# A change to a kernel

A Trainium2 kernel in Tile. Each change is traced through the code before it is run; then its result is given, and at the end why.

## The inputs

From the reference program:

~~~python
D_MODEL = 2048
BATCH = 1
SEQ = 256
DEPTH = 2
N_MIXERS = 2
N_CONV_LAYERS = (DEPTH + 1) // 2
N_GLA_LAYERS = DEPTH // 2
CONV_WIDTH = 31
GLA_HEADS = 4
GLA_DK = D_MODEL // 2
GLA_DV = D_MODEL
GLA_HEAD_K = GLA_DK // GLA_HEADS
GLA_HEAD_V = GLA_DV // GLA_HEADS
GLA_GATE_RANK = 16
GLA_GATE_TAU = 16.0
GLA_CHUNK = 64
GLA_IN_WIDTH = 2 * GLA_DK + 2 * GLA_DV + GLA_GATE_RANK
D_FF = -(-8 * D_MODEL // (3 * 256)) * 256
N_MOD = 6
EPS = 1e-6
kernel_name = "hybrid_conformerconv_gla_sandwich_adaln"
_drawn_inputs = setup_inputs
def setup_inputs(seed: int = 0) -> dict:
    key = jax.random.key(seed)
    ks = iter(jax.random.split(key, 32))
    D = D_MODEL
    def nrm(shape, scale):
        return jax.random.normal(next(ks), shape, jnp.float32) * scale
    def gain(shape):
        return 1.0 + nrm(shape, 0.02)
    return {
        "x": nrm((BATCH, SEQ, D), 1.0),
        "c": nrm((BATCH, D), 1.0),
        "w_ada": nrm((DEPTH, D, N_MOD * D), D ** -0.5),
        "b_ada": nrm((DEPTH, N_MOD * D), 0.02),
        "pre_mix_g": gain((DEPTH, D)),
        "post_mix_g": gain((DEPTH, D)),
        "pre_ffn_g": gain((DEPTH, D)),
        "post_ffn_g": gain((DEPTH, D)),
        "conv_w_pw1": nrm((N_CONV_LAYERS, D, 2 * D), D ** -0.5),
        "conv_b_pw1": nrm((N_CONV_LAYERS, 2 * D), 0.02),
        "conv_w_dw": nrm((N_CONV_LAYERS, CONV_WIDTH, D), CONV_WIDTH ** -0.5),
        "conv_b_dw": nrm((N_CONV_LAYERS, D), 0.02),
        "conv_ln_g": gain((N_CONV_LAYERS, D)),
        "conv_ln_b": nrm((N_CONV_LAYERS, D), 0.02),
        "conv_w_pw2": nrm((N_CONV_LAYERS, D, D), D ** -0.5),
        "conv_b_pw2": nrm((N_CONV_LAYERS, D), 0.02),
        "gla_w_in": nrm((N_GLA_LAYERS, D, GLA_IN_WIDTH), D ** -0.5),
        "gla_w_gate_up": nrm((N_GLA_LAYERS, GLA_GATE_RANK, GLA_DK), GLA_GATE_RANK ** -0.5),
        "gla_b_gate": nrm((N_GLA_LAYERS, GLA_DK), 0.02),
        "gla_norm_g": gain((N_GLA_LAYERS, GLA_DV)),
        "gla_w_out": nrm((N_GLA_LAYERS, GLA_DV, D), GLA_DV ** -0.5),
        "ffn_w_in": nrm((DEPTH, D, 2 * D_FF), D ** -0.5),
        "ffn_w_out": nrm((DEPTH, D_FF, D), D_FF ** -0.5),
    }
def setup_inputs(seed=0):
    import zlib
    import numpy as np
    out = dict(_drawn_inputs(seed))
    spreads = {}
    factors = {'post_mix_g': 3.116,
     'post_ffn_g': 3.977,
     'conv_b_pw1': 4.207,
     'conv_ln_g': 3.003,
     'gla_b_gate': 8.0,
     'gla_norm_g': 179.471,
     'conv_ln_b': 4.084,
     'conv_b_pw2': 2.7}
    for name, (base, spread) in spreads.items():
        noise = np.random.default_rng([zlib.crc32(name.encode()), seed]).standard_normal(out[name].shape)
        drawn = base * np.exp(spread * noise) if base else spread * noise
        out[name] = __import__('jax').numpy.asarray(drawn.astype(out[name].dtype))
    for name, factor in factors.items():
        out[name] = (out[name] * factor).astype(out[name].dtype)
    return out
~~~

## The kernel

This version passes the check below. Lines that stand in the diff are not repeated here, as marked.

~~~python
from contextlib import ExitStack
import concourse.bass as bass
import concourse.tile as tile
from concourse import mybir
from concourse._compat import with_exitstack
F32 = mybir.dt.float32
F32R = mybir.dt.float32r
I8 = mybir.dt.int8
AF = mybir.ActivationFunctionType
ALU = mybir.AluOpType
PSUM = bass.MemoryType.PSUM
P = 128
D = 2048
KD = D // P
T = 256
FF = 5632
KF = FF // P
KH = KF // 2
WIDTH = 31
PAD = WIDTH - 1
HEADS = 4
DK = 1024
KK = DK // P
RANK = 16
EPS = 1e-6
# ... lines 26 to 32 stand in the diff
PW1_OBS = [ob for i in range(KD) for ob in (i, KD + i)]
AQK_OBS = [2 * KK] + [ob for h in range(HEADS) for ob in (2 * h, 2 * h + 1, KK + 2 * h, KK + 2 * h + 1)]
def ffn_in_obs(half):
# ... lines 36 to 42 stand in the diff
    "wo": block_order(list(range(KD)), KD, 0),
}
for _l in range(2):
    ORDERS[f"in{_l}0"] = block_order(ffn_in_obs(0), KD, GROUP)
    ORDERS[f"in{_l}1"] = block_order(ffn_in_obs(1), KD, 0)
    for _h in range(2):
        ORDERS[f"out{_l}{_h}"] = block_order(list(range(KD)), KH, 0)
def spread(main, extra):
    out, done = [], 0
    for i, m in enumerate(main):
        out.append(m)
        want = (i + 1) * len(extra) // len(main)
        out.extend(extra[done:want])
        done = want
    return out
def tile_order():
    def w(name):
# ... lines 60 to 77 stand in the diff
NCOLS = _at
@with_exitstack
def trunk(ctx: ExitStack, tc: tile.TileContext, a: dict, out: bass.AP):
    nc = tc.nc
    const = ctx.enter_context(tc.tile_pool(name="const", bufs=1))
    rawp = ctx.enter_context(tc.tile_pool(name="rawp", bufs=5))
    hip = ctx.enter_context(tc.tile_pool(name="hip", bufs=4))
    lop = ctx.enter_context(tc.tile_pool(name="lop", bufs=4))
    tmp = ctx.enter_context(tc.tile_pool(name="tmp", bufs=2))
    ps = ctx.enter_context(tc.tile_pool(name="ps", bufs=4, space=PSUM))
# ... lines 88 to 101 stand in the diff
        return par[:, COLS[name][0] + i : COLS[name][0] + i + n]
    ones = const.tile([P, P], F32, tag="ones", name="ones")
    nc.vector.memset(ones, 1.0)
    mean_w = const.tile([P, P], F32, tag="mean_w", name="mean_w")
    nc.vector.memset(mean_w, 1.0 / D)
    inv_d = mean_w[:, 0:1]
    inv_e = const.tile([P, 1], F32, tag="inv_e", name="inv_e")
    nc.vector.memset(inv_e, HEADS / D)
    mhalf = const.tile([P, 2], F32, tag="mhalf", name="mhalf")
    nc.vector.memset(mhalf, -0.5)
    mod = const.tile([P, 2 * 6 * KD], F32, tag="mod", name="mod")
    der = const.tile([P, 8, KD], F32, tag="der", name="der")
# ... lines 114 to 153 stand in the diff
            lo = lop.tile([P, HALF * P], F32R, tag="lo", name=f"lo{state['emitted']}")
            nc.scalar.copy(hi, part)
            eng.tensor_tensor(out=lo, in0=part, in1=hi.bitcast(F32), op=ALU.subtract)
            halves[state["emitted"]] = (hi, lo)
            state["emitted"] += 1
    def pump(upto):
        while state["emitted"] <= upto and state["next"] < len(order):
            pump_one()
    def next_half():
# ... lines 163 to 168 stand in the diff
        for idx, (ob, k) in enumerate(ORDERS[name]):
            if idx % HALF == 0:
                w_hi, w_lo = next_half()
            if ob not in live:
                live[ob] = [ps.tile([P, 512], F32, tag="mm", name=f"{name}_{ob}")[:, :T], 0]
            acc, n = live[ob]
            s = slice((idx % HALF) * P, (idx % HALF + 1) * P)
            x_hi, x_lo = act(k)
            nc.tensor.matmul(acc, w_hi[:, s], x_hi, start=n == 0, stop=False)
            nc.tensor.matmul(acc, w_hi[:, s], x_lo, start=False, stop=False)
            nc.tensor.matmul(acc, w_lo[:, s], x_hi, start=False, stop=n == kts - 1)
            live[ob][1] = n + 1
            if n == kts - 1:
                live.pop(ob)
                on_done(ob, acc)
                if step is not None:
                    step()
    def h_act(k):
        return h_hi[:, k, :], h_lo[:, k, :]
    def sum_sq(ssp, sq, w, first, last):
        for t in range(2):
            nc.tensor.matmul(
                ssp[:, t : t + 1], sq[:, t * P : (t + 1) * P], w,
                start=first and t == 0, stop=last, skip_group_check=True,
# ... lines 193 to 254 stand in the diff
            nc.vector.memset(u[:, :PAD], 0.0)
        mean = ps2.tile([P, 512], F32, tag="rb", name="mean")[:, :T]
        first = {}
        def conv_done(ob, acc):
            if ob < KD:
                first[ob] = acc
                return
            b = ob - KD
            xa = first.pop(b)
            sg = cv.tile([P, T], F32, tag="sg", name=f"sg{b}", bufs=2)
            nc.scalar.activation(out=sg, in_=acc, func=AF.Sigmoid, bias=col("conv_b_pw1", ob))
            u = up[b % 3]
            nc.vector.scalar_tensor_tensor(
                out=u[:, PAD:], in0=xa, scalar=col("conv_b_pw1", b), in1=sg, op0=ALU.add, op1=ALU.mult
# ... lines 269 to 275 stand in the diff
                        out=o, in0=u[:, w : w + T], scalar1=cw, scalar2=col("conv_b_dw", b), op0=ALU.mult, op1=ALU.add
                    )
                elif w == 1:
                    nc.vector.tensor_scalar(out=o, in0=u[:, w : w + T], scalar1=cw, scalar2=None, op0=ALU.mult)
                else:
# ... lines 281 to 287 stand in the diff
        product("pw1", KD, h_act, conv_done)
        ssl = new_ss("ssl")
        for k in range(KD):
            nc.vector.tensor_tensor(out=uc[:, k, :], in0=uc[:, k, :], in1=mean, op=ALU.subtract)
            sq = new_sq(f"l_sq{k}")
            nc.scalar.square(sq, uc[:, k, :])
# ... lines 294 to 330 stand in the diff
                    i = ob - KF
                    g = gates.pop(i)
# ... lines 333 to 357 stand in the diff
        nc.vector.memset(sc0, 0.0)
        nc.vector.memset(sc1, 0.0)
        vt = y.rearrange("p (t k) n -> p t (k n)", t=2)
        with tc.tile_pool(name="scores", bufs=1) as sp:
            wgu = sp.tile([RANK, DK], F32, tag="wgu", name="wgu")
            nc.sync.dma_start(out=wgu, in_=a["wgu"])
            at = sp.tile([P, T], F32, tag="at", name="at")
            bc = sp.tile([P, KK, T], F32, tag="bc", name="bc")
            gm = y[:, :KK, :]
            keep = sp.tile([P, T], F32, tag="keep", name="keep")
            nc.vector.memset(keep, 1.0)
            work = []
            def gates():
                nc.scalar.preload_act_table_set("natural_log_exp_and_others")
                for j in range(KK):
                    z = ps2.tile([P, 512], F32, tag="acc", name=f"z{j}", bufs=2)[:, :T]
                    nc.tensor.matmul(z, wgu[:, j * P : (j + 1) * P], at[:RANK, :], start=True, stop=True)
                    bg = col("gla_b_gate", j)
                    nc.scalar.activation(out=bc[:, j, :], in_=z, func=AF.Abs, bias=bg)
                    nc.vector.tensor_scalar(
                        out=gm[:, j, :], in0=z, scalar1=bg, scalar2=0.0, op0=ALU.add, op1=ALU.min
                    )
                nc.scalar.activation(out=bc, in_=bc, func=AF.Exp, scale=-1.0)
                nc.scalar.activation(out=bc, in_=bc, func=AF.Ln, bias=1.0)
                nc.vector.tensor_tensor(out=gm, in0=gm, in1=bc, op=ALU.subtract)
                for j in range(KK):
                    nc.vector.tensor_tensor_scan(
                        out=bc[:, j, :], data0=keep, data1=gm[:, j, :], initial=0.0, op0=ALU.mult, op1=ALU.add
                    )
            qk = {}
            def level(h, s):
                q, k = qk[h]
                n = 2 * T // (2 * s)
                src = bc[:, 2 * h : 2 * h + 2, :].rearrange("p k (m s) -> p (k m) s", s=2 * s)
                e = sp.tile([P, 2, T], F32, tag="e", name=f"e{h}_{s}", bufs=3)
                ev = e.rearrange("p k (m s) -> p (k m) s", s=2 * s)
                nc.vector.tensor_tensor(
                    out=ev, in0=src, in1=src[:, :, s - 1 : s].to_broadcast([P, n, 2 * s]), op=ALU.subtract
                )
                for w, sgn, m in ((slice(0, s), -1.0, k), (slice(s, 2 * s), 1.0, q)):
                    nc.scalar.activation(out=ev[:, :, w], in_=ev[:, :, w], func=AF.Exp, scale=sgn / 16.0)
                    mv = m.rearrange("p k (m s) -> p (k m) s", s=2 * s)
                    nc.vector.tensor_tensor(out=ev[:, :, w], in0=ev[:, :, w], in1=mv[:, :, w], op=ALU.mult)
                sps = ps2.tile([P, 512], F32, tag="acc", name=f"s{h}_{s}", bufs=2)
                if s == P:
                    for j in range(2):
                        nc.tensor.matmul(sps[:, :P], e[:, j, :P], e[:, j, P:], start=j == 0, stop=j == 1)
                    nc.scalar.copy(sc0[:, h, P:], sps[:, :P])
                    return
                merge(h, sps, e, e, {64: 0, 32: 1, 16: 2, 8: 3, 4: 4, 2: 5, 1: 6}[s])
            def merge(h, sps, lhs, rhs, m):
                for t in range(2):
                    c = slice(t * P, (t + 1) * P)
                    for j in range(2):
                        nc.tensor.matmul(sps[:, c], lhs[:, j, c], rhs[:, j, c], start=j == 0, stop=j == 1)
                nc.vector.copy_predicated(sc0[:, h, :P], masks[:, m, :], sps[:, :P])
                nc.vector.copy_predicated(sc1[:, h, :], masks[:, m, :], sps[:, P:T])
            def diagonal(h):
                q, k = qk[h]
                sps = ps2.tile([P, 512], F32, tag="acc", name=f"s{h}_0", bufs=2)
                merge(h, sps, k, q, 7)
            def aqk_done(ob, acc):
                if ob == 2 * KK:
                    nc.scalar.copy(at[:RANK, :], acc[:RANK, :])
                    gates()
                    return
                h = (ob % KK) // 2
                if h not in qk:
                    qk[h] = [
                        sp.tile([P, 2, T], F32, tag=tag, name=f"{tag}{h}", bufs=HEADS) for tag in ("q", "k")
                    ]
                which = ob // KK
                nc.scalar.activation(
                    out=qk[h][which][:, ob % 2, :], in_=acc, func=AF.Copy, scale=1.0 if which else 0.0625
                )
                if which and ob % 2:
                    work.extend((h, s) for s in (128, 64, 32, 16, 8, 4, 2, 1, 0))
            def step(n=1):
                for _ in range(n):
                    if work:
                        h, s = work.pop(0)
                        if s:
                            level(h, s)
                        else:
                            diagonal(h)
            product("aqk", KD, h_act, aqk_done, step)
            accs = {}
            for idx, (ob, k) in enumerate(ORDERS["v"]):
                if idx % HALF == 0:
                    w_hi, w_lo = next_half()
                if ob % 4:
                    continue
                g = ob // 4
                if k == 0:
                    accs = [ps.tile([P, 512], F32, tag="mm", name=f"v{g}_{t}") for t in range(2)]
                s = slice((idx % HALF) * P, (idx % HALF + 4) * P)
                for t in range(2):
                    c = slice(t * P, (t + 1) * P)
                    nc.tensor.matmul(accs[t], h_hi[:, k, c], w_hi[:, s], start=k == 0, stop=False)
                    nc.tensor.matmul(accs[t], h_hi[:, k, c], w_lo[:, s], start=False, stop=False)
                    nc.tensor.matmul(accs[t], h_lo[:, k, c], w_hi[:, s], start=False, stop=k == KD - 1)
                if k == KD - 1:
                    for t in range(2):
                        nc.scalar.copy(vt[:, t, g * 512 : (g + 1) * 512], accs[t])
                if k % 2:
                    step()
            step(len(work))
        with tc.tile_pool(name="og", bufs=1) as op:
            o_hi = op.tile([P, KD, T], F32R, tag="o_hi", name="o_hi")
            o_lo = op.tile([P, KD, T], F32R, tag="o_lo", name="o_lo")
# ... lines 468 to 474 stand in the diff
                    nc.tensor.matmul(po, vt[:, 0, e], sc0[:, h, :], start=True, stop=False)
# ... lines 476 to 510 stand in the diff
    from concourse.bass_utils import run_bass_kernel_spmd
    f = {k: np.asarray(v) for k, v in inputs.items()}
    def tiles(w, name):
        seq = np.array(ORDERS[name])
        k, n = w.shape
        blocks = w.reshape(k // P, P, n // P, P)[seq[:, 1], :, seq[:, 0], :]
        t = blocks.reshape(len(seq) // TILE, TILE, P, P).transpose(0, 2, 1, 3)
        return np.ascontiguousarray(t).reshape(len(seq) // TILE, P, TILE * P)
    def columns(v):
        return v.reshape(-1, P).T
# ... lines 521 to 534 stand in the diff
        m[:, n, :] = (i > j) & ((i // (2 * s)) == (j // (2 * s))) & ((i // s) != (j // s))
    m[:, 7, :] = i == j
    arr["masks"] = m
    arr["ident"] = np.eye(P, dtype=np.float32)
    arr["pw1"] = tiles(f["conv_w_pw1"][0], "pw1")
    arr["pw2"] = tiles(f["conv_w_pw2"][0], "pw2")
    w_in = f["gla_w_in"][0]
    aqk = np.zeros((D, 2 * DK + P), w_in.dtype)
    aqk[:, : 2 * DK] = w_in[:, : 2 * DK]
    aqk[:, 2 * DK : 2 * DK + RANK] = w_in[:, 2 * DK + 2 * D :]
    arr["aqk"] = tiles(aqk, "aqk")
    arr["v"] = tiles(w_in[:, 2 * DK : 2 * DK + D], "v")
    arr["r"] = tiles(w_in[:, 2 * DK + D : 2 * DK + 2 * D], "r")
    arr["wo"] = tiles(f["gla_w_out"][0], "wo")
    arr["wgu"] = np.ascontiguousarray(f["gla_w_gate_up"][0])
    for l in range(2):
        for h in range(2):
            arr[f"in{l}{h}"] = tiles(f["ffn_w_in"][l], f"in{l}{h}")
            arr[f"out{l}{h}"] = tiles(f["ffn_w_out"][l][h * KH * P : (h + 1) * KH * P], f"out{l}{h}")
    nc = bacc.Bacc("TRN2", target_bir_lowering=False, num_devices=1)
    arrays, aps = {}, {}
    for name, v in arr.items():
        arrays[f"in_{name}_dram"] = v
        aps[name] = nc.dram_tensor(f"in_{name}_dram", v.shape, mybir.dt.from_np(v.dtype), kind="ExternalInput").ap()
    out = nc.dram_tensor("out_0_dram", (P, KD, T), F32, kind="ExternalOutput").ap()
    with tile.TileContext(nc) as tc:
        trunk(tc, aps, out)
    res = run_bass_kernel_spmd(nc, [arrays], core_ids=[0])
    got = np.asarray(res.results[0]["out_0_dram"])
    return np.ascontiguousarray(got.transpose(2, 1, 0).reshape(1, T, D))
~~~

## The check

Each version is built for the chip and then run in the instruction-level simulator with its race detector on. The run must end, and the outputs must be finite and agree with the reference within bounds. A version can fail by a data race, a semaphore race, a deadlock, NaN or inf, wrong values, a read of memory that it has not written, or a refusal by the build. The simulator fills memory that was never written with NaN and refuses most reads of bytes that still belong to an earlier tile. Tile gives a tile its slot at its first write; tiles of one tag take their slots in the order in which the code first writes them, while other ready work may be reordered; a deadlock over slots is found when the kernel is built.

## Change 1, to the kernel above

~~~diff
--- before.py
+++ after.py
@@ -26,7 +26,9 @@
 GROUP = 4
 TILE = 16
 HALF = 8
+POOL_TILES = 4
 SH1, SC1, GT1, SH2, SC2, GT2 = range(6)
+PE_CHUNKS = (GT1, SC2, SH2)
 def block_order(obs, kt, group):
     head, rest = obs[:group], obs[group:]
     return [(ob, k) for k in range(kt) for ob in head] + [(ob, k) for ob in rest for k in range(kt)]
@@ -36,7 +38,7 @@
     return [ob for i in range(half * KH, (half + 1) * KH) for ob in (i, KF + i)]
 ORDERS = {
     "pw1": block_order(PW1_OBS, KD, GROUP),
-    "pw2": block_order(list(range(KD)), KD, 0),
+    "pw2": block_order(list(range(KD)), KD, GROUP),
     "aqk": block_order(AQK_OBS, KD, GROUP),
     "v": [(4 * g + j, k) for g in range(4) for k in range(KD) for j in range(4)],
     "r": block_order(list(range(KD)), KD, 0),
@@ -60,18 +62,28 @@
         return [("w", name, i) for i in range(len(ORDERS[name]) // TILE)]
     def ada(layer, *chunks):
         return [("ada", layer, c * KD + i) for c in chunks for i in range(KD)]
-    order = ada(0, SC1, SH1) + w("pw1") + ada(0, GT1) + w("pw2") + ada(0, SC2, SH2)
-    order += spread(w("in00") + w("out00") + w("in01") + w("out01"), ada(0, GT2) + ada(1, SC1, SH1, GT1))
+    def adap(*chunks):
+        return [("adap", PE_CHUNKS.index(c), k) for c in chunks for k in range(KD)]
+    pw1, pw2 = w("pw1"), w("pw2")
+    late = adap(*PE_CHUNKS)
+    order = ada(0, SC1)
+    order[2:2] = [("par", 0, 0)]
+    order[4:4] = [("x", 0, 0)]
+    order += spread(ada(0, SH1), pw1[:GROUP])
+    order += spread(pw1[GROUP:], late[:28]) + late[28:36]
+    order += spread(pw2, late[36:])
+    ffn0 = w("in00") + w("out00") + w("in01") + w("out01")
+    order += spread(ffn0, ada(0, GT2) + ada(1, SC1, SH1, GT1) + [("masks", 0, 0)])
     order += w("aqk") + w("v")
     order += spread(w("r") + w("wo"), ada(1, SC2, SH2))
-    order += spread(w("in10") + w("out10") + w("in11") + w("out11"), ada(1, GT2))
+    order += spread(w("in10") + w("out10") + w("in11"), ada(1, GT2)) + w("out11")
     return order
 COLS = {}
 _at = 0
 for _name, _n in [
     ("pre_mix_g", 2 * KD), ("post_mix_g", 2 * KD), ("pre_ffn_g", 2 * KD), ("post_ffn_g", 2 * KD),
     ("conv_b_pw1", 2 * KD), ("conv_b_dw", KD), ("conv_ln_g", KD), ("conv_ln_b", KD), ("conv_b_pw2", KD),
-    ("gla_norm_g", KD), ("gla_b_gate", KK), ("b_ada", 2 * 6 * KD), ("conv_w_dw", KD * WIDTH),
+    ("gla_norm_g", KD), ("gla_b_gate", KK), ("b_ada", 2 * 6 * KD),
 ]:
     COLS[_name] = (_at, _n)
     _at += _n
@@ -88,14 +100,15 @@
     ps2 = ctx.enter_context(tc.tile_pool(name="ps2", bufs=1, space=PSUM))
     cb = const.tile([P, D], F32, tag="cb", name="cb")
     nc.sync.dma_start(out=cb, in_=a["c"].to_broadcast([P, D]))
-    x = const.tile([P, KD, T], F32, tag="x", name="x")
-    nc.sync.dma_start(out=x, in_=a["x"])
-    par = const.tile([P, NCOLS], F32, tag="par", name="par")
-    nc.sync.dma_start(out=par, in_=a["par"])
-    masks = const.tile([P, 8, P], I8, tag="masks", name="masks")
+    cc = const.tile([P, KD], F32, tag="cc", name="cc")
+    nc.sync.dma_start(out=cc, in_=a["ccol"])
     ident = const.tile([P, P], F32, tag="ident", name="ident")
     nc.sync.dma_start(out=ident, in_=a["ident"])
+    x = const.tile([P, KD, T], F32, tag="x", name="x")
+    par = const.tile([P, NCOLS], F32, tag="par", name="par")
+    masks = const.tile([P, 8, P], I8, tag="masks", name="masks")
     nc.scalar.activation(out=cb, in_=cb, func=AF.Silu)
+    nc.scalar.activation(out=cc, in_=cc, func=AF.Silu)
     def col(name, i):
         return par[:, COLS[name][0] + i : COLS[name][0] + i + 1]
     def cols(name, i, n):
@@ -114,40 +127,98 @@
     h_hi = const.tile([P, KD, T], F32R, tag="h_hi", name="h_hi")
     h_lo = const.tile([P, KD, T], F32R, tag="h_lo", name="h_lo")
     y = const.tile([P, KD, T], F32, tag="y", name="y")
-    masks_f = y[:, :4, :].rearrange("p k t -> p (k t)").rearrange("p (m n) -> p m n", m=8)
-    nc.sync.dma_start(out=masks_f, in_=a["masks"])
-    nc.vector.tensor_copy(masks, masks_f)
+    s_y = const.tile([P, T], F32, tag="s_y", name="s_y")
+    s_z = const.tile([P, T], F32, tag="s_z", name="s_z")
+    s_xz = const.tile([P, T], F32, tag="s_xz", name="s_xz")
+    s_xx = const.tile([P, T], F32, tag="s_xx", name="s_xx")
     order = tile_order()
     ahead = 3
     state = {"next": 0, "emitted": 0, "used": 0}
     halves = {}
+    waiting = []
     def modcol(layer, n, k=1):
         at = layer * 6 * KD + n
         return mod[:, at : at + k]
-    def gained(layer, chunk, name):
-        kind = {SC1: 0, GT1: 1, SC2: 2, GT2: 3}[chunk]
-        return der[:, layer * 4 + kind, :], cols(name, layer * KD, KD)
+    def chunk_done(layer, chunk):
+        m = modcol(layer, chunk * KD, KD)
+        kinds = {SC1: (0, "pre_mix_g"), GT1: (1, "post_mix_g"), SC2: (2, "pre_ffn_g"), GT2: (3, "post_ffn_g")}
+        if chunk in kinds:
+            kind, g = kinds[chunk]
+            nc.vector.scalar_tensor_tensor(
+                out=der[:, layer * 4 + kind, :], in0=m, scalar=1.0 if kind in (0, 2) else 0.0,
+                in1=cols(g, layer * KD, KD), op0=ALU.add, op1=ALU.mult,
+            )
+    rows = {}
+    def ada_rows(raw, n, k):
+        if k == 0:
+            rows[n] = ps2.tile([P, 512], F32, tag="ss", name=f"ada{n}")
+        for j in range(4):
+            nc.tensor.matmul(
+                rows[n][32 * j : 32 * j + 1, :], cc[:, k : k + 1], raw[:, j * 512 : (j + 1) * 512],
+                start=k == 0, stop=k == KD - 1,
+            )
+        if k < KD - 1:
+            return
+        got = rows.pop(n)
+        flat = rawp.tile([P, TILE * P], F32, tag="raw", name=f"flat{n}")
+        for j in range(4):
+            r = slice(32 * j, 32 * j + 1)
+            if j % 2:
+                nc.vector.tensor_copy(flat[:1, j * 512 : (j + 1) * 512], got[r, :])
+            else:
+                nc.scalar.copy(flat[:1, j * 512 : (j + 1) * 512], got[r, :])
+        pc = ps2.tile([P, 512], F32, tag="ss", name=f"adac{n}")
+        for b in range(KD):
+            nc.tensor.matmul(
+                pc[:, b : b + 1], flat[:1, b * P : (b + 1) * P], ones[:1, 0:1],
+                start=True, stop=True,
+            )
+        chunk = PE_CHUNKS[n]
+        nc.vector.tensor_tensor(
+            out=modcol(0, chunk * KD, KD), in0=pc[:, :KD], in1=cols("b_ada", chunk * KD, KD), op=ALU.add
+        )
+        chunk_done(0, chunk)
+    def run_waiting(upto):
+        while waiting and waiting[0][0] <= upto:
+            waiting.pop(0)[1]()
     def pump_one():
         kind, name, i = order[state["next"]]
         state["next"] += 1
+        if kind == "x":
+            nc.sync.dma_start(out=x, in_=a["x"])
+            return
+        if kind == "par":
+            nc.sync.dma_start(out=par, in_=a["par"])
+            return
         raw = rawp.tile([P, TILE * P], F32, tag="raw", name=f"raw{state['next']}")
+        if kind == "masks":
+            mv = raw[:, : 8 * P].rearrange("p (m n) -> p m n", m=8)
+            nc.sync.dma_start(out=mv, in_=a["masks"])
+            nc.vector.tensor_copy(masks, mv)
+            return
+        if kind == "adap":
+            nc.sync.dma_start(out=raw, in_=a["w_ada_d"][name, i])
+            waiting.append((state["emitted"], lambda: ada_rows(raw, name, i)))
+            return
         if kind == "ada":
             nc.sync.dma_start(out=raw, in_=a["w_ada"][name, i])
             nc.vector.scalar_tensor_tensor(
                 out=raw, in0=raw, scalar=1.0, in1=cb, op0=ALU.mult, op1=ALU.mult, accum_out=modcol(name, i)
             )
-            if i % KD == KD - 1:
-                chunk = i // KD
-                m = modcol(name, chunk * KD, KD)
-                nc.vector.tensor_tensor(out=m, in0=m, in1=cols("b_ada", name * 6 * KD + chunk * KD, KD), op=ALU.add)
-                gains = {SC1: "pre_mix_g", GT1: "post_mix_g", SC2: "pre_ffn_g", GT2: "post_ffn_g"}
-                if chunk in gains:
-                    d, g = gained(name, chunk, gains[chunk])
-                    plus = 1.0 if chunk in (SC1, SC2) else 0.0
-                    nc.vector.scalar_tensor_tensor(out=d, in0=m, scalar=plus, in1=g, op0=ALU.add, op1=ALU.mult)
+            if i % KD == KD - 1 or (name, i // KD) == (0, SH1):
+                first = i if i // KD == SH1 and name == 0 else i - KD + 1
+                m = modcol(name, first, i + 1 - first)
+                nc.vector.tensor_tensor(
+                    out=m, in0=m, in1=cols("b_ada", name * 6 * KD + first, i + 1 - first), op=ALU.add
+                )
+                if i % KD == KD - 1:
+                    chunk_done(name, i // KD)
+            if (name, i // KD) == (0, SH1):
+                modulate(i % KD, rbx, 0, 0, SH1)
             return
         nc.sync.dma_start(out=raw, in_=a[name][i])
-        eng = nc.gpsimd if name in ("pw1", "pw2") else nc.vector
+        on_pool = name in ("pw1", "pw2") or (name in ("in00", "in10", "aqk") and i < POOL_TILES)
+        eng = nc.gpsimd if on_pool else nc.vector
         for j in range(2):
             part = raw[:, j * HALF * P : (j + 1) * HALF * P]
             hi = hip.tile([P, HALF * P], F32R, tag="hi", name=f"hi{state['emitted']}")
@@ -163,6 +234,7 @@
         i = state["used"]
         state["used"] += 1
         pump(i + ahead)
+        run_waiting(i)
         return halves.pop(i)
     def product(name, kts, act, on_done, step=None):
         live = {}
@@ -193,62 +265,100 @@
             )
     def new_ss(name):
         return ps2.tile([P, 512], F32, tag="ss", name=name)[:, :2]
-    def rstd(ssp, name):
-        r0 = tmp.tile([P, 2], F32, tag="r0", name=f"{name}_r0")
-        nc.vector.tensor_scalar(out=r0, in0=ssp, scalar1=EPS, scalar2=None, op0=ALU.add)
-        r1 = tmp.tile([P, 2], F32, tag="r1", name=f"{name}_r1")
-        nc.gpsimd.tensor_tensor(out=r1, in0=r0, in1=mhalf, op=ALU.pow)
-        dg = tmp.tile([P, 2, P], F32, tag="dg", name=f"{name}_dg")
-        nc.vector.tensor_tensor(
-            out=dg,
-            in0=ident.unsqueeze(1).to_broadcast([P, 2, P]),
-            in1=r1.unsqueeze(2).to_broadcast([P, 2, P]),
-            op=ALU.mult,
-        )
-        rb = ps2.tile([P, 512], F32, tag="rb", name=f"{name}_rb")[:, :T]
+    def power(src, name):
+        r = tmp.tile([P, 2], F32, tag="r1", name=f"{name}_r1", bufs=4)
+        nc.gpsimd.tensor_tensor(out=r, in0=src, in1=mhalf, op=ALU.pow)
+        return r
+    def spread_tokens(rs, name):
+        n = len(rs)
+        dg = tmp.tile([P, 2 * n, P], F32, tag="dg", name=f"{name}_dg", bufs=1)
+        for j, r in enumerate(rs):
+            nc.vector.tensor_tensor(
+                out=dg[:, 2 * j : 2 * j + 2, :],
+                in0=ident.unsqueeze(1).to_broadcast([P, 2, P]),
+                in1=r.unsqueeze(2).to_broadcast([P, 2, P]),
+                op=ALU.mult,
+            )
+        rb = ps2.tile([P, 512], F32, tag="rb", name=f"{name}_rb")[:, : n * T]
         nc.tensor.matmul(rb, ones, dg.rearrange("p a b -> p (a b)"), start=True, stop=True)
         return rb
+    def rstd(ssp, name):
+        r0 = tmp.tile([P, 2], F32, tag="r0", name=f"{name}_r0", bufs=4)
+        nc.vector.tensor_scalar(out=r0, in0=ssp, scalar1=EPS, scalar2=None, op0=ALU.add)
+        return spread_tokens([power(r0, name)], name)
     def new_sq(name):
         return tmp.tile([P, T], F32, tag="sq", name=name, bufs=3)
     def split(src, hi, lo):
         nc.scalar.copy(hi, src)
         nc.vector.tensor_tensor(out=lo, in0=src, in1=hi.bitcast(F32), op=ALU.subtract)
-    def modulated(rb, layer, kind, chunk):
+    def modulate(k, rb, layer, kind, chunk):
+        t = tmp.tile([P, T], F32, tag="t", name=f"mt{layer}{kind}{k}", bufs=4)
+        sh = modcol(layer, chunk * KD + k)
+        nc.vector.scalar_tensor_tensor(
+            out=t, in0=x[:, k, :], scalar=der[:, layer * 4 + kind, k : k + 1], in1=rb, op0=ALU.mult, op1=ALU.mult
+        )
+        nc.scalar.activation(out=h_hi[:, k, :], in_=t, func=AF.Identity, bias=sh)
+        nc.vector.scalar_tensor_tensor(
+            out=h_lo[:, k, :], in0=t, scalar=sh, in1=h_hi[:, k, :].bitcast(F32), op0=ALU.add, op1=ALU.subtract
+        )
+    def grow(total, term, first):
+        if first:
+            nc.vector.tensor_copy(total, term)
+        else:
+            nc.vector.tensor_tensor(out=total, in0=total, in1=term, op=ALU.add)
+    def square_into(total, src, name, first, **kw):
+        if first:
+            nc.scalar.activation(out=total, in_=src, func=AF.Square, **kw)
+            return
+        sq = new_sq(name)
+        nc.scalar.activation(out=sq, in_=src, func=AF.Square, **kw)
+        nc.vector.tensor_tensor(out=total, in0=total, in1=sq, op=ALU.add)
+    def gather(ob, name):
+        z = y[:, ob, :]
+        square_into(s_z, z, f"{name}_z{ob}", ob == 0)
+        if ob == 0:
+            nc.vector.tensor_tensor(out=s_xz, in0=z, in1=x[:, ob, :], op=ALU.mult)
+        else:
+            t = tmp.tile([P, T], F32, tag="t", name=f"{name}_xz{ob}", bufs=4)
+            nc.vector.tensor_tensor(out=t, in0=z, in1=x[:, ob, :], op=ALU.mult)
+            nc.vector.tensor_tensor(out=s_xz, in0=s_xz, in1=t, op=ALU.add)
+        square_into(s_xx, x[:, ob, :], f"{name}_x{ob}", ob == 0)
+    def junction(name, layer, kind, chunk):
+        mm = ps2.tile([P, 512], F32, tag="ss", name=f"{name}_m")[:, :8]
+        for j, s in enumerate((s_xx, s_y, s_z, s_xz)):
+            sum_sq(mm[:, 2 * j : 2 * j + 2], s, inv_d, j == 0, True)
+        m = tmp.tile([P, 8], F32, tag="m", name=f"{name}_ms", bufs=1)
+        nc.vector.tensor_copy(m, mm)
+        r0 = tmp.tile([P, 2], F32, tag="r0", name=f"{name}_r0", bufs=4)
+        nc.vector.tensor_scalar(out=r0, in0=m[:, 2:4], scalar1=EPS, scalar2=None, op0=ALU.add)
+        ry = power(r0, f"{name}y")
+        e = tmp.tile([P, 2], F32, tag="r0", name=f"{name}_e", bufs=4)
+        nc.vector.tensor_tensor(out=e, in0=m[:, 4:6], in1=ry, op=ALU.mult)
+        nc.vector.scalar_tensor_tensor(out=e, in0=m[:, 6:8], scalar=2.0, in1=e, op0=ALU.mult, op1=ALU.add)
+        nc.vector.tensor_tensor(out=e, in0=e, in1=ry, op=ALU.mult)
+        nc.vector.tensor_tensor(out=e, in0=e, in1=m[:, 0:2], op=ALU.add)
+        nc.vector.tensor_scalar(out=e, in0=e, scalar1=0.0, scalar2=EPS, op0=ALU.max, op1=ALU.add)
+        rx = power(e, f"{name}x")
+        both = spread_tokens([ry, rx], name)
+        pump(state["used"])
+        run_waiting(state["used"])
         for k in range(KD):
-            t = tmp.tile([P, T], F32, tag="t", name=f"mt{layer}{kind}{k}", bufs=3)
-            sh = modcol(layer, chunk * KD + k)
-            nc.vector.scalar_tensor_tensor(
-                out=t, in0=x[:, k, :], scalar=der[:, layer * 4 + kind, k : k + 1], in1=rb, op0=ALU.mult, op1=ALU.mult
-            )
-            nc.scalar.activation(out=h_hi[:, k, :], in_=t, func=AF.Identity, bias=sh)
-            nc.vector.scalar_tensor_tensor(
-                out=h_lo[:, k, :], in0=t, scalar=sh, in1=h_hi[:, k, :].bitcast(F32), op0=ALU.add, op1=ALU.subtract
-            )
-    def update(rb, layer, kind, name, last):
-        ssp = None if last else new_ss(name)
-        for k in range(KD):
-            t = tmp.tile([P, T], F32, tag="t", name=f"{name}_t{k}", bufs=3)
-            nc.vector.scalar_tensor_tensor(
-                out=t, in0=y[:, k, :], scalar=der[:, layer * 4 + kind, k : k + 1], in1=rb, op0=ALU.mult, op1=ALU.mult
-            )
-            nc.vector.tensor_tensor(out=x[:, k, :], in0=x[:, k, :], in1=t, op=ALU.add)
-            if last:
-                if k % 4 == 3:
-                    nc.sync.dma_start(out=out[:, k - 3 : k + 1, :], in_=x[:, k - 3 : k + 1, :])
-            else:
-                sq = new_sq(f"{name}_sq{k}")
-                nc.scalar.square(sq, x[:, k, :])
-                sum_sq(ssp, sq, inv_d, k == 0, k == KD - 1)
-        return ssp
+            nc.vector.tensor_tensor(out=y[:, k, :], in0=y[:, k, :], in1=both[:, :T], op=ALU.mult)
+            nc.vector.tensor_tensor(out=x[:, k, :], in0=x[:, k, :], in1=y[:, k, :], op=ALU.add)
+            modulate(k, both[:, T:], layer, kind, chunk)
+    ssx = None
+    pump(-1)
+    while order[state["next"]][0] != "w" and order[state["next"]] != ("ada", 0, SH1 * KD):
+        pump_one()
     ssx = new_ss("ssx")
     for k in range(KD):
         sq = new_sq(f"x_sq{k}")
         nc.scalar.square(sq, x[:, k, :])
         sum_sq(ssx, sq, inv_d, k == 0, k == KD - 1)
     rbx = rstd(ssx, "nx")
-    pump(0)
-    modulated(rbx, 0, 0, SH1)
     with tc.tile_pool(name="conv", bufs=1) as cv:
+        dw = cv.tile([P, KD, WIDTH], F32, tag="dw", name="dw")
+        nc.sync.dma_start(out=dw, in_=a["dw"])
         uc = cv.tile([P, KD, T], F32, tag="uc", name="uc")
         up = [cv.tile([P, PAD + T], F32, tag=f"up{i}", name=f"up{i}") for i in range(3)]
         for u in up:
@@ -269,7 +379,7 @@
             )
             ca = ps2.tile([P, 512], F32, tag="acc", name=f"ca{b}", bufs=2)
             for w in range(WIDTH):
-                cw = col("conv_w_dw", b * WIDTH + w)
+                cw = dw[:, b, w : w + 1]
                 o = ca[:, (w % 2) * T : (w % 2 + 1) * T]
                 if w == 0:
                     nc.vector.tensor_scalar(
@@ -281,7 +391,7 @@
                     nc.vector.scalar_tensor_tensor(
                         out=o, in0=u[:, w : w + T], scalar=cw, in1=o, op0=ALU.mult, op1=ALU.add
                     )
-            half = tmp.tile([P, T], F32, tag="t", name=f"cs{b}", bufs=3)
+            half = tmp.tile([P, T], F32, tag="t", name=f"cs{b}", bufs=4)
             nc.scalar.copy(half, ca[:, T:])
             nc.vector.tensor_tensor(out=uc[:, b, :], in0=ca[:, :T], in1=half, op=ALU.add)
             nc.tensor.matmul(mean, mean_w, uc[:, b, :], start=b == 0, stop=b == KD - 1)
@@ -294,37 +404,29 @@
             sum_sq(ssl, sq, inv_d, k == 0, k == KD - 1)
         rbl = rstd(ssl, "nl")
         for k in range(KD):
-            t = tmp.tile([P, T], F32, tag="t", name=f"lt{k}", bufs=3)
+            t = tmp.tile([P, T], F32, tag="t", name=f"lt{k}", bufs=4)
             nc.vector.scalar_tensor_tensor(
                 out=t, in0=uc[:, k, :], scalar=col("conv_ln_g", k), in1=rbl, op0=ALU.mult, op1=ALU.mult
             )
             nc.scalar.activation(out=t, in_=t, func=AF.Silu, bias=col("conv_ln_b", k))
             split(t, h_hi[:, k, :], h_lo[:, k, :])
-        ssy = new_ss("ssy0")
         def pw2_done(ob, acc):
-            sq = new_sq(f"p_sq{ob}")
-            nc.scalar.activation(out=sq, in_=acc, func=AF.Square, bias=col("conv_b_pw2", ob))
+            b = col("conv_b_pw2", ob)
             nc.vector.tensor_scalar(
-                out=y[:, ob, :], in0=acc, scalar1=col("conv_b_pw2", ob), scalar2=None, op0=ALU.add
-            )
-            sum_sq(ssy, sq, inv_d, ob == 0, ob == KD - 1)
+                out=y[:, ob, :], in0=acc, scalar1=b, scalar2=der[:, 1, ob : ob + 1], op0=ALU.add, op1=ALU.mult
+            )
+            square_into(s_y, acc, f"p_y{ob}", ob == 0, bias=b)
+            gather(ob, "p")
         product("pw2", KD, h_act, pw2_done)
-    def mix_to_ffn(ssy, layer):
-        rb = rstd(ssy, f"my{layer}")
-        ss = update(rb, layer, 1, f"mu{layer}", False)
-        rb2 = rstd(ss, f"mx{layer}")
-        pump(state["used"])
-        modulated(rb2, layer, 2, SH2)
     def ffn(layer):
         with tc.tile_pool(name=f"ffn{layer}", bufs=1) as fp:
             m_hi = fp.tile([P, KH, T], F32R, tag="m_hi", name=f"m_hi{layer}")
             m_lo = fp.tile([P, KH, T], F32R, tag="m_lo", name=f"m_lo{layer}")
-            ssy = None
             for half in range(2):
                 gates = {}
                 def in_done(ob, acc):
                     if ob < KF:
-                        g = fp.tile([P, T], F32, tag="g", name=f"g{layer}{ob}", bufs=2)
+                        g = tmp.tile([P, T], F32, tag="t", name=f"g{layer}{ob}", bufs=4)
                         nc.scalar.activation(out=g, in_=acc, func=AF.Silu)
                         gates[ob] = g
                         return
@@ -333,25 +435,20 @@
                     nc.vector.tensor_tensor(out=g, in0=acc, in1=g, op=ALU.mult)
                     split(g, m_hi[:, i - half * KH, :], m_lo[:, i - half * KH, :])
                 product(f"in{layer}{half}", KD, h_act, in_done)
-                if half == 1:
-                    ssy = new_ss(f"ssf{layer}")
                 def out_done(ob, acc):
+                    yo = y[:, ob, :]
                     if half == 0:
-                        nc.scalar.copy(y[:, ob, :], acc)
+                        nc.scalar.copy(yo, acc)
                         return
-                    nc.vector.tensor_tensor(out=y[:, ob, :], in0=acc, in1=y[:, ob, :], op=ALU.add)
-                    sq = new_sq(f"f_sq{layer}{ob}")
-                    nc.scalar.square(sq, y[:, ob, :])
-                    sum_sq(ssy, sq, inv_d, ob == 0, ob == KD - 1)
+                    nc.vector.tensor_tensor(out=yo, in0=acc, in1=yo, op=ALU.add)
+                    square_into(s_y, yo, f"f_y{layer}{ob}", ob == 0)
+                    nc.scalar.activation(out=yo, in_=yo, func=AF.Copy, scale=der[:, 4 * layer + 3, ob : ob + 1])
+                    if layer == 0:
+                        gather(ob, f"f{layer}")
                 product(f"out{layer}{half}", KH, lambda k: (m_hi[:, k, :], m_lo[:, k, :]), out_done)
-        return ssy
-    mix_to_ffn(ssy, 0)
-    ssf = ffn(0)
-    rb = rstd(ssf, "fy0")
-    ss = update(rb, 0, 3, "fu0", False)
-    rb2 = rstd(ss, "fx0")
-    pump(state["used"])
-    modulated(rb2, 1, 0, SH1)
+    junction("j0", 0, 2, SH2)
+    ffn(0)
+    junction("j1", 1, 0, SH1)
     with tc.tile_pool(name="gla", bufs=1) as gp:
         sc0 = gp.tile([P, HEADS, T], F32, tag="sc0", name="sc0")
         sc1 = gp.tile([P, HEADS, P], F32, tag="sc1", name="sc1")
@@ -468,7 +565,7 @@
             on = {}
             def attend(h):
                 ssp = new_ss(f"sso{h}")
-                o = op.tile([P, 4, T], F32, tag="o", name=f"o{h}", bufs=2)
+                o = [op.tile([P, T], F32, tag="o", name=f"o{h}{j}", bufs=6) for j in range(4)]
                 for j in range(4):
                     e = slice((4 * h + j) * P, (4 * h + j + 1) * P)
                     po = ps2.tile([P, 512], F32, tag="acc", name=f"po{h}{j}", bufs=2)[:, :T]
@@ -476,35 +573,42 @@
                     nc.tensor.matmul(po[:, P:], vt[:, 1, e], sc1[:, h, :], start=False, stop=True)
                     sq = new_sq(f"o_sq{h}{j}")
                     nc.scalar.square(sq, po)
-                    nc.vector.tensor_copy(o[:, j, :], po)
+                    nc.vector.tensor_copy(o[j], po)
                     sum_sq(ssp, sq, inv_e, j == 0, j == 3)
                 rbo = rstd(ssp, f"no{h}")
                 for j in range(4):
                     nc.vector.scalar_tensor_tensor(
-                        out=o[:, j, :], in0=o[:, j, :], scalar=col("gla_norm_g", 4 * h + j), in1=rbo,
+                        out=o[j], in0=o[j], scalar=col("gla_norm_g", 4 * h + j), in1=rbo,
                         op0=ALU.mult, op1=ALU.mult,
                     )
                 on[h] = o
             def r_done(ob, acc):
-                sr = tmp.tile([P, T], F32, tag="t", name=f"sr{ob}", bufs=3)
+                sr = tmp.tile([P, T], F32, tag="t", name=f"sr{ob}", bufs=4)
                 nc.scalar.activation(out=sr, in_=acc, func=AF.Silu)
-                nc.vector.tensor_tensor(out=sr, in0=sr, in1=on[ob // 4][:, ob % 4, :], op=ALU.mult)
+                nc.vector.tensor_tensor(out=sr, in0=sr, in1=on[ob // 4][ob % 4], op=ALU.mult)
                 split(sr, o_hi[:, ob, :], o_lo[:, ob, :])
                 if ob % 4 == 1 and ob // 4 + 1 < HEADS:
                     attend(ob // 4 + 1)
             attend(0)
             product("r", KD, h_act, r_done)
-            ssy = new_ss("ssy1")
             def wo_done(ob, acc):
-                sq = new_sq(f"w_sq{ob}")
-                nc.scalar.square(sq, acc)
-                nc.vector.tensor_copy(y[:, ob, :], acc)
-                sum_sq(ssy, sq, inv_d, ob == 0, ob == KD - 1)
+                nc.scalar.activation(out=y[:, ob, :], in_=acc, func=AF.Copy, scale=der[:, 5, ob : ob + 1])
+                square_into(s_y, acc, f"w_y{ob}", ob == 0)
+                gather(ob, "w")
             product("wo", KD, lambda k: (o_hi[:, k, :], o_lo[:, k, :]), wo_done)
-    mix_to_ffn(ssy, 1)
-    ssf = ffn(1)
-    rb = rstd(ssf, "fy1")
-    update(rb, 1, 3, "fu1", True)
+    junction("j2", 1, 2, SH2)
+    ffn(1)
+    ss = new_ss("ss_end")
+    sum_sq(ss, s_y, inv_d, True, True)
+    rb = rstd(ss, "end")
+    rs = tmp.tile([P, T], F32, tag="t", name="end_rs", bufs=4)
+    nc.scalar.copy(rs, rb)
+    for eng, by, blocks in ((nc.vector, rb, range(0, 10)), (nc.gpsimd, rs, range(10, KD))):
+        for k in blocks:
+            eng.tensor_tensor(out=y[:, k, :], in0=y[:, k, :], in1=by, op=ALU.mult)
+            eng.tensor_tensor(out=x[:, k, :], in0=x[:, k, :], in1=y[:, k, :], op=ALU.add)
+            if k % 2:
+                nc.sync.dma_start(out=out[:, k - 1 : k + 1, :], in_=x[:, k - 1 : k + 1, :])
 def kernel(**inputs):
     import numpy as np
     import concourse.bacc as bacc
@@ -521,14 +625,14 @@
     arr = {}
     arr["x"] = np.ascontiguousarray(f["x"][0].T.reshape(KD, P, T).transpose(1, 0, 2))
     arr["c"] = f["c"].reshape(1, D)
+    arr["ccol"] = np.ascontiguousarray(f["c"].reshape(KD, P).T)
+    arr["w_ada_d"] = np.stack([f["w_ada"][0][:, c * D : (c + 1) * D].reshape(KD, P, D) for c in PE_CHUNKS])
     arr["w_ada"] = np.ascontiguousarray(f["w_ada"].transpose(0, 2, 1)).reshape(2, 6 * KD, P, D)
     par = np.empty((P, NCOLS), f["x"].dtype)
     for name, (at, n) in COLS.items():
-        if name == "conv_w_dw":
-            par[:, at : at + n] = f[name][0].reshape(WIDTH, KD, P).transpose(2, 1, 0).reshape(P, n)
-        else:
-            par[:, at : at + n] = columns(f[name])
+        par[:, at : at + n] = columns(f[name])
     arr["par"] = par
+    arr["dw"] = np.ascontiguousarray(f["conv_w_dw"][0].reshape(WIDTH, KD, P).transpose(2, 1, 0))
     i, j = np.meshgrid(np.arange(P), np.arange(P))
     m = np.zeros((P, 8, P), np.float32)
     for n, s in enumerate((64, 32, 16, 8, 4, 2, 1)):
~~~

### Trace

1. Hunks, in order.
- Constants `POOL_TILES`, `PE_CHUNKS`; `pw2` gains a head group of 4.
- `tile_order` adds `par`, `x`, `masks` and 48 `adap` entries. `COLS` loses `conv_w_dw`.
- Constants: new `cc`; `x`, `par`, `masks` loaded later; `s_y`, `s_z`, `s_xz`, `s_xx` new.
- `chunk_done`, `ada_rows` (tag `ss`, bufs 1; `flat` in tag `raw`, bufs 5), `run_waiting`, new `pump_one` kinds, Pool splits.
- `power`, `spread_tokens` (`rb` up to 512 columns), `modulate`, `gather`, `junction`.
- `dw` tile; `pw2_done`; ffn `g` moved to tag `t` (bufs 4); `out_done`; `o` as six slots; `wo_done`; the end on DVE and Pool.
- Host: `ccol`, `w_ada_d`, `dw`.

2. Opening order. `order[2:2]` puts `par` after two ada tiles and `order[4:4]` puts `x` after three. The `while` loop runs all of SC1 and stops at `("ada", 0, 0)`, since SH1 is 0. `chunk_done` reads `par` at the 16th SC1 tile, after its DMA. The squares read `x` after its DMA. `rbx` is assigned before any SH1 entry is pumped. Closed.

3. Is `h_hi[:, k]` written before pw1 reads it? `spread(ada(0, SH1), pw1[:4])` places tile 0 after SH1 0..3, tile 1 after 4..7, tile 3 after 12..15. With the head of 4, a tile of 16 blocks covers 4 values of k, so tile 0 reads k 0..3 and tile 3 reads k 12..15. Each SH1 column gets its bias (`first = i`) before `modulate`. Closed.

4. `ada_rows` values. `cc[p,k]` is silu(c[128k+p]) and `raw` is rows 128k.. of the chunk, so partition 32j gets columns 512j... of the chunk. The four open groups are in one bank but in four quadrants. The Trainium skill's PSUM page says zero regions are bank × quadrant, so `start=k == 0` in one leaves the others' bits. Outputs start at 0/32/64/96, which the TensorE page allows. `flat[:1]` lands at partition 0, and `pc[p,b] = flat[128b+p]` has K=1. Each of the 16 starts clears bits, not data, and nothing accumulates later. `b_ada` column `chunk*KD` is layer 0's. The lambda holds the locals of its own call. Closed.

5. Can `ss` and `raw` lock at the end of pw1? pw1 has 32 tiles, 64 halves. Entry late j follows tile 4+j, so its threshold is 2(5+j); late[27] has 64, late[28..35] also 64. pw1 calls `run_waiting` up to 63 only, so late[27..35] run at half 64, after `ssl` is traced. Raw order: late27..35, pw2 t0, t1, flat1. `ss` order: rows1, ssl, adac1, rows2.
- late27..31 fill 5 slots. Their matmuls need only rows1, already open; they are ready and can go ahead of the stalled `ssl`.
- late32..35 then take 4 slots and wait for rows2.
- The fifth slot serves t0, whose halves 64, 65 take the `hi` slots of 60, 61; it frees.
- t1 follows with halves 66, 67, in the slots of 62, 63, released by pw1, which does not need `ssl`.
- flat1 takes the slot, rows1 is copied and released, ssl runs, adac1 runs, rows2 opens and late32..35 drain.
The count is exactly 5, with no cycle.

6. Chunk 0 to 1: late15 runs at half 40. `pump(43)` has by then pumped t20, late16, t21. Only late16 is held while flat0 waits. No cycle.

7. End of pw2. Spread of 16 tiles and 12 entries puts late47 after the last tile, threshold 96; pw2 uses up to 95. `junction` traces `j0_m`, then `run_waiting(96)`. `ss`: rows2, j0_m, adac2. Raw: late47, in00 t0, t1, flat2. Those two tiles need halves 96..99, freed when pw2's matmuls end; none needs j0_m. flat2 is reachable, rows2 releases, j0_m runs, adac2 runs. SH2's `mod` is written before `modulate` in trace order. Closed.

8. Are the gains ready? `der[:, 1]` (GT1, chunk 0) is traced at half 40, before pw2_done. SC2 finishes at half 64. Layer 0 GT2 is the first 16 of 65 extras, long before out01. Layer 1 SC1, SH1, GT1 end within ffn0, and `masks` is pumped after its last tile, ahead of aqk. `ada(1, GT2)` ends before out11 begins, so `der[:, 7]` exists at `out_done` half 1. SC2, SH2 of layer 1 end with wo's last tile, which `pump(i + 3)` passes. Closed.

9. `junction` arithmetic. Columns are xx, y, z, xz. `e = z*ry`, then `2*xz + e`, times ry, plus xx: this is the mean of (x + ry·z)². `start` is true only for j=0, t=0; later columns find clear bits and overwrite. `s_y` squares the ungained value in all three producers (before the in-place gain in `out_done`), while `z` is the gained one. `gather` runs with ob 0 first in pw2 as well, since the head finishes 0,1,2,3. Closed.

10. Operand legality. `both` is 512 fp32, one bank. `y*both` and `modulate` have one PSUM input each. Pool reads `e`, `r0`, `mhalf`, and at the end `rs`, all SBUF. Output pairs are 0..9 and 10..15, each stored at odd k. Closed.

11. `o` slots: at ob%4==1 two of the old head's are consumed, so 2 + 4 = 6 slots suffice. `rb`: rbx's last reader precedes `mean`'s first write. The ffn `g` holds one `t` slot at a time. PSUM: 4 + ss + rb + 2 acc = 8 banks.

12. Space, bytes. Constants: cb 8192, cc 64, ident 512, x 16384, par 440·4=1760, masks 1024, ones and mean_w 1024, inv_e and mhalf 12, mod 768, der 512, h_hi/h_lo/y 49152, sums 4096: 83500. raw 40960, hi and lo 32768. tmp: r0, r1 64, dg 2048, sq 3072, t 4096, m 32: 9312. Base 166540. ffn adds 45056: 211596. og with sc0/sc1 adds 32768+6144+6144=45056: the same. The SBUF page has about 208 KiB; about 1,200 remain, and rounding small tiles to 32 bytes costs about 250. It fits on the printed tiles.

13. Host arrays: `dw` is (P, KD, WIDTH), matching `dw[:, b, w]`; `w_ada_d[name, i]` is [P, D]. Closed.

14. Weighing: no fault was found. The riskiest new access is `flat1` in tag `raw` while late32..35 hold four of five slots. It closes because t0 and t1 pass through the fifth and need only pw1's halves. Residual risk lies in that tight ordering, the partition-96 output and the small space margin. The forecast is a pass.

Verdict before the run: it passes the check (chance of passing: 80 in 100).

### Result

The version passed the check.

## Why change 1 passed

A near version read memory that it had not written, or went out of bounds:

~~~text
RuntimeError: Attempt to read data for sbuf tensor mod_95 (id: 16) accessed memory that's uninitialized
~~~

From that version to this one:

~~~diff
--- before.py
+++ after.py
@@ -77,5 +77,5 @@
     order += w("aqk") + w("v")
     order += spread(w("r") + w("wo"), ada(1, SC2, SH2))
-    order += spread(w("in10") + w("out10") + w("in11") + w("out11"), ada(1, GT2))
+    order += spread(w("in10") + w("out10") + w("in11"), ada(1, GT2)) + w("out11")
     return order
 COLS = {}
@@ -342,4 +342,5 @@
         both = spread_tokens([ry, rx], name)
         pump(state["used"])
+        run_waiting(state["used"])
         for k in range(KD):
             nc.vector.tensor_tensor(out=y[:, k, :], in0=y[:, k, :], in1=both[:, :T], op=ALU.mult)
~~~

The easiest place to break is the last projection step of SH2. Its `("adap", 2, 15)` entry follows the last `pw2` tile, so `waiting` holds it at threshold 96. `pw2` consumes halves 64 to 95, and `next_half` calls `run_waiting(i)` with i at most 95. In `junction("j0", 0, 2, SH2)`, `run_waiting(state["used"])` has `used` at 96. It therefore traces the last `ada_rows`, which writes `modcol(0, chunk * KD, KD)`, before `modulate` reads `sh`.

Without that line, the reads precede any write of those columns in the traced program. The near version's message names `mod`, which fits; the message does not give the instruction, so the likely one is the first `modulate` using `sh`. The rule comes from the check and the code: `modulate`'s read of these columns of `mod` needs an earlier traced write.

The other differing line guards a separate read. With 16 extras spread over 132 tiles, the last GT2 entry follows the last `out11` tile, while `out_done` already reads `der[:, 4 * layer + 3, ob : ob + 1]` at block 0. That would concern `der`, not `mod`, and comes later; as a separate fault it is not run. Here GT2 ends before `out11` starts.

The trace in hindsight. The forecast was right. Step 7 decided it: threshold 96, `pw2` reaching only 95, then `run_waiting(96)` before `modulate`. Step 8 closed the second risk by placing `ada(1, GT2)` before `out11`. The recount confirms 64 halves for `pw1`, thresholds 40, 64 and 96, 440 parameter columns, 211596 bytes and a margin of about 1,200. Step 14 ranked the `flat1` slot order as riskiest, whereas the near run failed at the place of step 7. The pass settles for the checker the doubts over slot order, space and the output at partition 96; it says nothing about the chip.

To carry over. When work is queued behind a counter threshold, compare the largest threshold with the last count at which the queue is drained before the first reader. When producers are interleaved with a consumer's tiles, check that the last producer of each value is traced before that consumer's first read of it.
